# A change to a kernel

A Trainium2 kernel in Tile. Each change is traced through the code before it is run; then its result is given, and at the end why.

## The inputs

From the reference program:

~~~python
D_MODEL = 1024
BATCH = 1
SEQ = 512
DEPTH = 1
CHUNK = 64
Q_BLOCK = 128
D_A = D_MODEL // 2
N_A = 64
H_A = D_A // N_A
LORA_W = max(32, int(round(1.8 * D_A ** 0.5 / 32)) * 32)
LORA_A = max(32, int(round(1.8 * D_A ** 0.5 / 32)) * 32)
LORA_G = max(32, int(round(0.6 * D_A ** 0.8 / 32)) * 32)
LNX_EPS = 64e-5
D_B = D_MODEL // 2
HD_B = 64
H_B = D_B // HD_B
D_FF = ((8 * D_MODEL // 3 + 255) // 256) * 256
RMS_EPS = 1e-6
SHIFT_COLS = 3 * D_A + LORA_W + LORA_A + LORA_G
FOX_COLS = 3 * D_B + H_B
IN_COLS = SHIFT_COLS + FOX_COLS + 2 * D_MODEL
kernel_name = "rwkv7_fox_gated_macaron_block"
_drawn_inputs = setup_inputs
def setup_inputs(seed: int = 0) -> dict:
    key = jax.random.key(seed)
    ks = jax.random.split(key, 28)
    L = DEPTH
    f32 = jnp.float32
    def nrm(k, shape, scale):
        return jax.random.normal(k, shape, f32) * scale
    def gain(k, shape):
        return 1.0 + 0.05 * jax.random.normal(k, shape, f32)
    return {
        "x": nrm(ks[0], (BATCH, SEQ, D_MODEL), 1.0),
        "ffn1_norm": gain(ks[1], (L, D_MODEL)),
        "ffn1_w1": nrm(ks[2], (L, D_MODEL, D_FF), D_MODEL ** -0.5),
        "ffn1_w3": nrm(ks[3], (L, D_MODEL, D_FF), D_MODEL ** -0.5),
        "ffn1_w2": nrm(ks[4], (L, D_FF, D_MODEL), D_FF ** -0.5),
        "mix_norm": gain(ks[5], (L, D_MODEL)),
        "w_in": nrm(ks[6], (L, D_MODEL, IN_COLS), D_MODEL ** -0.5),
        "shift_mu": jax.random.uniform(ks[7], (L, SHIFT_COLS), f32),
        "rwkv_w0": jax.random.uniform(ks[8], (L, D_A), f32, -6.5, -1.5),
        "rwkv_w_up": nrm(ks[9], (L, LORA_W, D_A), 0.5 * LORA_W ** -0.5),
        "rwkv_a0": nrm(ks[10], (L, D_A), 0.1),
        "rwkv_a_up": nrm(ks[11], (L, LORA_A, D_A), LORA_A ** -0.5),
        "rwkv_g_up": nrm(ks[12], (L, LORA_G, D_A), LORA_G ** -0.5),
        "rwkv_k_k": 0.85 + 0.05 * jax.random.normal(ks[13], (L, D_A), f32),
        "rwkv_k_a": gain(ks[14], (L, D_A)),
        "rwkv_r_k": nrm(ks[15], (L, H_A, N_A), 0.1),
        "rwkv_lnx_g": gain(ks[16], (L, D_A)),
        "rwkv_lnx_b": nrm(ks[17], (L, D_A), 0.02),
        "rwkv_proj": nrm(ks[18], (L, D_A, D_MODEL), D_A ** -0.5),
        "fox_f_bias": 2.0 + 0.5 * jax.random.normal(ks[19], (L, H_B), f32),
        "fox_q_norm": gain(ks[20], (L, HD_B)),
        "fox_k_norm": gain(ks[21], (L, HD_B)),
        "fox_proj": nrm(ks[22], (L, D_B, D_MODEL), D_B ** -0.5),
        "w_out": nrm(ks[23], (L, D_MODEL, D_MODEL), D_MODEL ** -0.5),
        "ffn2_norm": gain(ks[24], (L, D_MODEL)),
        "ffn2_w1": nrm(ks[25], (L, D_MODEL, D_FF), D_MODEL ** -0.5),
        "ffn2_w3": nrm(ks[26], (L, D_MODEL, D_FF), D_MODEL ** -0.5),
        "ffn2_w2": nrm(ks[27], (L, D_FF, D_MODEL), D_FF ** -0.5),
        "final_norm": gain(jax.random.fold_in(key, 99), (D_MODEL,)),
    }
def setup_inputs(seed=0):
    import zlib
    import numpy as np
    out = dict(_drawn_inputs(seed))
    spreads = {}
    factors = {'rwkv_w_up': 8.0,
     'rwkv_a0': 5.371,
     'rwkv_k_k': 4.188,
     'rwkv_k_a': 3.855,
     'rwkv_lnx_g': 4.191,
     'rwkv_lnx_b': 8.0,
     'fox_q_norm': 7.86,
     'fox_k_norm': 8.0,
     'ffn2_norm': 3.047}
    for name, (base, spread) in spreads.items():
        noise = np.random.default_rng([zlib.crc32(name.encode()), seed]).standard_normal(out[name].shape)
        drawn = base * np.exp(spread * noise) if base else spread * noise
        out[name] = __import__('jax').numpy.asarray(drawn.astype(out[name].dtype))
    for name, factor in factors.items():
        out[name] = (out[name] * factor).astype(out[name].dtype)
    return out
~~~

## The kernel

This version passes the check below. Parts that the changes do not touch are left out, as marked.

~~~python
import math
from contextlib import ExitStack
import concourse.bass as bass
import concourse.tile as tile
from concourse import mybir
from concourse.masks import make_identity
from concourse._compat import with_exitstack
F32 = mybir.dt.float32
F32R = mybir.dt.float32r
BF16 = mybir.dt.bfloat16
AF = mybir.ActivationFunctionType
ALU = mybir.AluOpType
AX = mybir.AxisListType
PSUM = bass.MemoryType.PSUM
DRAM = bass.MemoryType.DRAM
P = 128
T = 512
D = 1024
KD = D // P
DFF = 2816
KF = DFF // P
DA = 512
NP = DA // P
C = 32
NC = T // C
NB = T // P
RMS_EPS = 1e-6
LNX_EPS = 64e-5
DEC = math.exp(-0.5)
PAR_FFN1, PAR_MIX, PAR_FFN2, PAR_MU = 0, 8, 16, 24
PAR_MUA, PAR_MUG = 36, 37
PAR_W0, PAR_A0, PAR_KK, PAR_KA, PAR_RK, PAR_LG, PAR_LB = 38, 42, 46, 50, 54, 58, 62
PAR_Q, PAR_K, PAR_F = 66, 67, 68
PAR_N = 69
COL_W = 3 * DA
COL_G = COL_W + 64
COL_Q = COL_W + 160
COL_KF = COL_Q + 512
COL_VF = COL_KF + 512
COL_F = COL_VF + 512
COL_GA = COL_F + 8
COL_GB = COL_GA + D
# ... lines 43 to 48 left out
    w_out, ffn2_norm, ffn2_w1, ffn2_w3, ffn2_w2, final_norm, out, dbg=None,
):
    nc = tc.nc
    dve, act, pool, pe = nc.vector, nc.scalar, nc.gpsimd, nc.tensor
    cp = ctx.enter_context(tc.tile_pool(name="cp", bufs=1))
    xp = ctx.enter_context(tc.tile_pool(name="xp", bufs=1))
    wp = ctx.enter_context(tc.tile_pool(name="wp", bufs=2))
    tp = ctx.enter_context(tc.tile_pool(name="tp", bufs=4))
    pm = ctx.enter_context(tc.tile_pool(name="pm", bufs=3, space=PSUM))
    pr = ctx.enter_context(tc.tile_pool(name="pr", bufs=3, space=PSUM))
    pf = ctx.enter_context(tc.tile_pool(name="pf", bufs=2, space=PSUM))
    dp = ctx.enter_context(tc.tile_pool(name="dp", bufs=1, space=DRAM))
    def dump(name, ap):
        if dbg is not None and name in dbg:
            nc.gpsimd.dma_start(dbg[name], ap)
    def bank(name, pool_=None):
        pool_ = pool_ or pm
        return pool_.tile([P, T], F32, tag="b", name=name)
    def tmp(name, shape=(P, T), dt=F32, tag="t", **kw):
        return tp.tile(list(shape), dt, tag=tag, name=name, **kw)
    ident = cp.tile([P, P], F32, name="ident")
    make_identity(nc, ident)
    identb = cp.tile([P, P], BF16, name="identb")
    dve.tensor_copy(identb[:], ident[:])
    ones = cp.tile([P, P], F32, name="ones")
    dve.memset(ones[:], 1.0)
    bones = cp.tile([P, P], F32, name="bones")
# ... lines 76 to 90 stand in the diff
        for j, strict in ((0, ALU.is_gt), (1, ALU.is_ge)):
            v = gmask[b * 32:(b + 1) * 32, j, :]
            pool.affine_select(out=v, in_=v, compare_op=strict, fill=0.0, base=0,
                               pattern=[[1, C]], channel_multiplier=-1)
    dmask = cp.tile([P, P], BF16, name="dmask")
    pool.memset(dmask[:], 0.0)
    pool.affine_select(out=dmask[:], in_=dmask[:], compare_op=ALU.is_ge, fill=-1e30, base=0,
                       pattern=[[-1, P]], channel_multiplier=1)
    sel = cp.tile([72, 8, P], BF16, name="sel")
    pool.memset(sel[:], 0.0)
    for b in range(3):
# ... lines 102 to 137 stand in the diff
            nc.sync.dma_start(raw[:, :, c0:c0 + src.shape[1]],
                              src.rearrange("(k p) c -> p k c", p=P))
        hi = wp.tile([P, kt, n], F32R, tag="whi", name="whi")
        lo = wp.tile([P, kt, n], F32R, tag="wlo", name="wlo")
        act.copy(hi[:], raw[:])
        dve.tensor_tensor(lo[:], raw[:], hi[:].bitcast(F32), op=ALU.subtract)
        return hi, lo
    def mm3(ps, whi, wlo, xhi, xlo, first, last):
# ... lines 146 to 151 stand in the diff
        else:
            dve.tensor_copy(dst_hi, src)
        dve.tensor_tensor(dst_lo, src, dst_hi.bitcast(F32), op=ALU.subtract)
    xctx = ExitStack()
    rtp = xctx.enter_context(tc.tile_pool(name="xr1", bufs=1, side="right"))
    xT = [rtp.tile([P, T], F32, name=f"xT{c}") for c in range(KD)]
# ... lines 158 to 164 stand in the diff
            hi = xp.tile([P, T], F32R, tag=f"xh{c}", name=f"xh{c}")
            lo = xp.tile([P, T], F32R, tag=f"xl{c}", name=f"xl{c}")
            dve.tensor_scalar(hi[:], xT[c][:], g, None, op0=ALU.mult)
# ... lines 168 to 173 stand in the diff
                act.activation(sq[:], xT[c][:], AF.Square)
                pool.tensor_tensor(s.acc[:], s.acc[:], sq[:], op=ALU.add)
            s.hi[c], s.lo[c] = hi, lo
            s.n += 1
        def finish(s):
# ... lines 179 to 203 stand in the diff
                c0 = j * P
                w1h, w1l = load_w([(0, w1[0][:, c0:c0 + P])], KD, P)
                w3h, w3l = load_w([(0, w3[0][:, c0:c0 + P])], KD, P)
                pa = bank("pa")
# ... lines 208 to 213 stand in the diff
                act.activation(sa[:], a[:], AF.Silu)
                b = tmp("fb")
                dve.tensor_tensor(b[:], pb[:], nrm.rstd[:], op=ALU.mult)
                h = tmp("fh")
                dve.tensor_tensor(h[:], b[:], sa[:], op=ALU.mult)
                hi = hp.tile([P, T], F32R, name=f"hh{j}")
                lo = hp.tile([P, T], F32R, name=f"hl{j}")
                split(hi[:], lo[:], h[:], "dve")
                hh.append(hi)
                hl.append(lo)
            for m in range(KD):
                ps = bank("pd")
                for k0, kn in ((0, 8), (8, 8), (16, 6)):
                    wh, wl = load_w([(0, w2[0][k0 * P:(k0 + kn) * P, m * P:(m + 1) * P])], kn, P)
                    for k in range(kn):
                        kk = k0 + k
                        mm3(ps[:], wh[:, k, :], wl[:, k, :], hh[kk][:], hl[kk][:], kk == 0, kk == KF - 1)
                dve.scalar_tensor_tensor(xT[m][:], ps[:], 0.5, xT[m][:], op0=ALU.mult, op1=ALU.add)
                nxt(m)
    mix = Norm(PAR_MIX)
    xsave = dp.tile([KD, P, T], F32, name="xsave")
# ... lines 235 to 242 stand in the diff
    W = w_in[0]
    def win(c0, n=P):
        return [(0, W[:, c0:c0 + n])]
    nrm2 = Norm(PAR_FFN2)
    with ExitStack() as mx:
        rp = mx.enter_context(tc.tile_pool(name="rp", bufs=1))
        sctx = ExitStack()
        sp = sctx.enter_context(tc.tile_pool(name="sp", bufs=1))
# ... lines 251 to 271 stand in the diff
        mix.cols(ps[0:96, :], wh, wl, 96)
# ... lines 273 to 316 stand in the diff
            act.activation(rn[:], rn[:], AF.Ln)
            act.activation(rn[:], rn[:], AF.Exp, scale=-0.5)
            dve.tensor_tensor(kk[:], kk[:], rn[:], op=ALU.mult)
            t = tmp("kt")
            dve.tensor_scalar(t[:], a[:], -1.0, pc(PAR_KA + p), op0=ALU.add, op1=ALU.mult)
            dve.scalar_tensor_tensor(k[:], t[:], 1.0, k[:], op0=ALU.add, op1=ALU.mult)
            ka = tmp("kka")
            pool.tensor_tensor(ka[:], kk[:], a[:], op=ALU.mult)
            BK = t2.tile([P, NC, 2, C], F32, name="BK", tag="BK", bufs=2)
            dve.tensor_tensor(BK[:, :, 0, :], ch(ka), ch(Pi), op=ALU.mult)
            dve.tensor_tensor(BK[:, :, 1, :], ch(k), ch(Pi), op=ALU.mult)
            for q in range(2):
# ... lines 329 to 345 stand in the diff
                for q in range(2):
                    s = slice(q * 64, (q + 1) * 64)
                    o = slice((1 - q) * 64, (2 - q) * 64)
                    for c in range(8):
                        cc = g * 8 + c
                        pe.matmul(gp[o, c], BK[s, cc], G[p][q][s, cc], start=True, stop=True)
                for q in range(2):
                    o = slice((1 - q) * 64, (2 - q) * 64)
                    dve.tensor_tensor(
                        G[p][q][o, g * 8:(g + 1) * 8].rearrange("p c a t -> p c (a t)"),
                        gp[o].rearrange("p c a t -> p c (a t)"),
                        gmask[o].rearrange("p a t -> p (a t)").unsqueeze(1).broadcast_to([64, 8, 2 * C]),
                        op=ALU.mult)
            for q in range(2):
                r0 = (1 - q) * 64
# ... lines 361 to 369 stand in the diff
        for t in range(1, C):
            pv = Tall[:, C * C:C * C + t * t].rearrange("p (a b) -> p a b", b=t)
# ... lines 372 to 442 stand in the diff
        nf = tmp("nf", (72, T))
        act.activation(nf[FR, :], fz[FR, :], AF.Abs)
# ... lines 445 to 453 stand in the diff
        dve.tensor_tensor(nf[FR, :], fz[FR, :], cst[0:8, :], op=ALU.subtract)
# ... lines 455 to 474 stand in the diff
        rtok = rp.tile([P, NB], F32, name="rtok")
        dve.tensor_copy(rtok[:], rtk[:, 0:NB])
        vw = [load_w([(0, W[k0 * P:(k0 + 2) * P, COL_VF:COL_VF + 512])], 2, 512) for k0 in range(0, KD, 2)]
        vt = []
        vps = [bank(f"pv{b}", q_) for b, q_ in zip(range(NB), (pm, pm, pf, pf))]
        for kg, (wh, wl) in enumerate(vw):
            for b in range(NB):
                bs = slice(b * P, (b + 1) * P)
                for k in range(2):
                    kk = kg * 2 + k
                    mm3(vps[b][:], mix.hi[kk][:, bs], mix.lo[kk][:, bs], wh[:, k, :], wl[:, k, :],
                        kk == 0, kk == KD - 1)
        for b in range(NB):
# ... lines 488 to 501 stand in the diff
                    bs = slice(b * P, n)
                    lp = pf.tile([P, T], F32, tag="b", name="lp")
# ... lines 504 to 596 stand in the diff
    with tc.tile_pool(name="fin", bufs=1) as fp:
        fg = fp.tile([P, D], F32, name="fg")
        nc.gpsimd.dma_start(fg[:], final_norm.unsqueeze(0).broadcast_to([P, D]))
        for b in range(NB):
            bs = slice(b * P, (b + 1) * P)
# ... lines 602 to 608 left out
            for g in range(2):
                sq = tmp("osq")
# ... lines 611 to 620 left out
def kernel(**inputs):
# ... lines 622 to 626 left out
    for name in _INS:
        a = np.ascontiguousarray(inputs[name])
        arrays[f"in_{name}_dram"] = a
        args.append(nc.dram_tensor(f"in_{name}_dram", a.shape, mybir.dt.from_np(a.dtype), kind="ExternalInput").ap())
# ... lines 631 to 635 left out
~~~

## The check

Each version is built for the chip and then run in the instruction-level simulator with its race detector on. The run must end, and the outputs must be finite and agree with the reference within bounds. A version can fail by a data race, a semaphore race, a deadlock, NaN or inf, wrong values, a read of memory that it has not written, or a refusal by the build. The simulator fills memory that was never written with NaN and refuses most reads of bytes that still belong to an earlier tile. Tile gives a tile its slot at its first write; tiles of one tag take their slots in the order in which the code first writes them, while other ready work may be reordered; a deadlock over slots is found when the kernel is built.

## Change 1, to the kernel above

~~~diff
--- before.py
+++ after.py
@@ -76,15 +76,14 @@
     dve.memset(bones[:], 0.0)
     dve.memset(bones[0:64, 0:64], 1.0)
     dve.memset(bones[64:128, 64:128], 1.0)
+    bonesr = cp.tile([P, P], F32R, name="bonesr")
+    dve.tensor_copy(bonesr[:], bones[:])
     epsr = cp.tile([P, 1], F32, name="epsr")
     dve.memset(epsr[:], RMS_EPS)
     epsl = cp.tile([P, 1], F32, name="epsl")
     dve.memset(epsl[:], LNX_EPS)
     onec = cp.tile([P, 1], F32, name="onec")
     dve.memset(onec[:], 1.0)
-    cmask = cp.tile([P, T], F32, name="cmask")
-    pool.memset(cmask[:], 1.0)
-    pool.memset(cmask[:].rearrange("p (c t) -> p c t", t=C)[:, :, 0:1], 0.0)
     gmask = cp.tile([P, 2, C], F32, name="gmask")
     pool.memset(gmask[:], 1.0)
     for b in range(4):
@@ -102,36 +101,6 @@
         v = sel[b * 32:b * 32 + 8]
         pool.affine_select(out=v, in_=v, compare_op=ALU.not_equal, fill=1.0, base=0,
                            pattern=[[-1, 8], [0, P]], channel_multiplier=1)
-    rows = cp.tile([PAR_N, P], F32, name="rows")
-    pool.memset(rows[:], 0.0)
-    def par_rows(r, n, ap, w=P):
-        nc.gpsimd.dma_start(rows[r:r + n, 0:w], ap.rearrange("(a b) -> a b", b=w))
-    par_rows(PAR_FFN1, 8, ffn1_norm[0])
-    par_rows(PAR_MIX, 8, mix_norm[0])
-    par_rows(PAR_FFN2, 8, ffn2_norm[0])
-    par_rows(PAR_MU, 12, shift_mu[0, 0:COL_W])
-    par_rows(PAR_MUA, 1, shift_mu[0, COL_W:COL_G], 64)
-    par_rows(PAR_MUG, 1, shift_mu[0, COL_G:COL_Q], 96)
-    for r, ap in ((PAR_W0, rwkv_w0), (PAR_A0, rwkv_a0), (PAR_KK, rwkv_k_k), (PAR_KA, rwkv_k_a),
-                  (PAR_LG, rwkv_lnx_g), (PAR_LB, rwkv_lnx_b)):
-        par_rows(r, 4, ap[0])
-    nc.gpsimd.dma_start(rows[PAR_RK:PAR_RK + 4, :], rwkv_r_k[0].rearrange("(a h) n -> a (h n)", h=2))
-    for r, ap in ((PAR_Q, fox_q_norm), (PAR_K, fox_k_norm)):
-        for h in range(2):
-            nc.gpsimd.dma_start(rows[r:r + 1, h * 64:(h + 1) * 64], ap)
-    nc.gpsimd.dma_start(rows[PAR_F:PAR_F + 1, 64:72], fox_f_bias)
-    par = cp.tile([P, PAR_N], F32, name="par")
-    ptp = bank("ptp")
-    pe.transpose(ptp[:, 0:PAR_N], rows[:], ident[0:PAR_N, 0:PAR_N])
-    dve.tensor_copy(par[:], ptp[:, 0:PAR_N])
-    dve.tensor_scalar(par[:, PAR_Q:PAR_Q + 1], par[:, PAR_Q:PAR_Q + 1], 0.125, None, op0=ALU.mult)
-    def pc(i):
-        return par[:, i:i + 1]
-    loraw = cp.tile([P, DA], F32, name="loraw")
-    nc.gpsimd.dma_start(loraw[0:32, :], rwkv_w_up[0])
-    nc.gpsimd.dma_start(loraw[32:64, :], rwkv_a_up[0])
-    gup = cp.tile([96, DA], F32, name="gup")
-    nc.gpsimd.dma_start(gup[:], rwkv_g_up[0])
     def load_w(aps, kt, n):
         raw = wp.tile([P, kt, n], F32, tag="raw", name="raw", bufs=3)
         for c0, src in aps:
@@ -146,6 +115,16 @@
         pe.matmul(ps, whi, xhi, start=first, stop=False)
         pe.matmul(ps, whi, xlo, start=False, stop=False)
         pe.matmul(ps, wlo, xhi, start=False, stop=last)
+    def ln_act(out, in_, **kw):
+        pre = act.preload_act_table_set("natural_log_exp_and_others")
+        tc.keep_in_program_order(pre)
+        tc.keep_in_program_order(act.activation(out, in_, AF.Ln, **kw))
+    def headsum(ps, src):
+        hi, lo = tmp("shi", dt=F32R), tmp("slo", dt=F32R)
+        dve.tensor_copy(hi[:], src)
+        dve.tensor_tensor(lo[:], src, hi[:].bitcast(F32), op=ALU.subtract)
+        pe.matmul(ps, bonesr[:], hi[:], start=True, stop=False)
+        pe.matmul(ps, bonesr[:], lo[:], start=False, stop=True)
     def split(dst_hi, dst_lo, src, hi_eng="act"):
         if hi_eng == "act":
             act.copy(dst_hi, src)
@@ -158,7 +137,7 @@
     class Norm:
         def __init__(s, gain):
             s.hi, s.lo, s.gain, s.n = [None] * KD, [None] * KD, gain, 0
-            s.acc = xp.tile([P, T], F32, tag="acc", name="acc")
+            s.acc = None
             s.rstd = None
         def add(s, c):
             g = pc(s.gain + c)
@@ -168,6 +147,7 @@
             dve.scalar_tensor_tensor(lo[:], xT[c][:], g, hi[:].bitcast(F32),
                                      op0=ALU.mult, op1=ALU.subtract)
             if s.n == 0:
+                s.acc = xp.tile([P, T], F32, tag="acc", name="acc", bufs=2)
                 act.activation(s.acc[:], xT[c][:], AF.Square)
             else:
                 sq = tmp("sq")
@@ -179,25 +159,60 @@
             ps = bank("ssum")
             pe.matmul(ps[:], ones[:], s.acc[:], start=True, stop=True)
             ln = tmp("rln")
-            act.activation(ln[:], ps[:], AF.Ln, bias=epsr[:, 0:1], scale=1.0 / D)
+            ln_act(ln[:], ps[:], bias=epsr[:, 0:1], scale=1.0 / D)
             s.rstd = xp.tile([P, T], F32, tag="rstd", name="rstd")
             act.activation(s.rstd[:], ln[:], AF.Exp, scale=-0.5)
         def cols(s, ps, whi, wlo, m):
             for k in range(KD):
                 mm3(ps, whi[:, k, 0:m], wlo[:, k, 0:m], s.hi[k][:], s.lo[k][:], k == 0, k == KD - 1)
+    par = cp.tile([P, PAR_N], F32, name="par")
+    def pc(i):
+        return par[:, i:i + 1]
+    g1 = rtp.tile([8, P], F32, name="g1")
+    nc.scalar.dma_start(g1[:], ffn1_norm[0].rearrange("(a b) -> a b", b=P))
+    gtp = bank("gtp")
+    pe.transpose(gtp[:, 0:8], g1[:], ident[0:8, 0:8])
+    dve.tensor_copy(par[:, 0:8], gtp[:, 0:8])
     nrm = Norm(PAR_FFN1)
     with tc.tile_pool(name="x0", bufs=1) as x0:
-        xin = x0.tile([P, NB, D], F32, name="xin")
-        for b in range(NB):
-            nc.sync.dma_start(xin[:, b, :], x[0, b * P:(b + 1) * P, :])
+        xin = [x0.tile([P, NB, D // 4], F32, name=f"xin{g}") for g in range(4)]
+        for g in range(4):
+            nc.sync.dma_start(xin[g][:], x[0, :, g * 256:(g + 1) * 256].rearrange("(b p) c -> p b c", p=P))
         for c in range(KD):
             ps = bank("xtp")
             for b in range(NB):
-                pe.transpose(ps[:, b * P:(b + 1) * P], xin[:, b, c * P:(c + 1) * P], ident[:])
+                pe.transpose(ps[:, b * P:(b + 1) * P], xin[c // 2][:, b, (c % 2) * P:(c % 2 + 1) * P], ident[:])
             act.copy(xT[c][:], ps[:])
             nrm.add(c)
-    nrm.finish()
-    def ffn(nrm, w1, w3, w2, nxt):
+    rows = rtp.tile([PAR_N, P], F32, name="rows")
+    loraw = cp.tile([P, DA], F32, name="loraw")
+    gup = cp.tile([96, DA], F32, name="gup")
+    pool.memset(rows[:], 0.0)
+    def load_params():
+        def par_rows(r, n, ap, w=P):
+            nc.sync.dma_start(rows[r:r + n, 0:w], ap.rearrange("(a b) -> a b", b=w))
+        par_rows(PAR_MIX, 8, mix_norm[0])
+        par_rows(PAR_FFN2, 8, ffn2_norm[0])
+        par_rows(PAR_MU, 12, shift_mu[0, 0:COL_W])
+        par_rows(PAR_MUA, 1, shift_mu[0, COL_W:COL_G], 64)
+        par_rows(PAR_MUG, 1, shift_mu[0, COL_G:COL_Q], 96)
+        for r, ap in ((PAR_W0, rwkv_w0), (PAR_A0, rwkv_a0), (PAR_KK, rwkv_k_k), (PAR_KA, rwkv_k_a),
+                      (PAR_LG, rwkv_lnx_g), (PAR_LB, rwkv_lnx_b)):
+            par_rows(r, 4, ap[0])
+        nc.sync.dma_start(rows[PAR_RK:PAR_RK + 4, :], rwkv_r_k[0].rearrange("(a h) n -> a (h n)", h=2))
+        for r, ap in ((PAR_Q, fox_q_norm), (PAR_K, fox_k_norm)):
+            for h in range(2):
+                nc.sync.dma_start(rows[r:r + 1, h * 64:(h + 1) * 64], ap)
+        nc.sync.dma_start(rows[PAR_F:PAR_F + 1, 64:72], fox_f_bias)
+        nc.sync.dma_start(loraw[0:32, :], rwkv_w_up[0])
+        nc.sync.dma_start(loraw[32:64, :], rwkv_a_up[0])
+        nc.sync.dma_start(gup[:], rwkv_g_up[0])
+    def place_params():
+        ptp = bank("ptp")
+        pe.transpose(ptp[:, 0:PAR_N], rows[:], ident[0:PAR_N, 0:PAR_N])
+        dve.tensor_copy(par[:, 8:PAR_N], ptp[:, 8:PAR_N])
+        dve.tensor_scalar(par[:, PAR_Q:PAR_Q + 1], par[:, PAR_Q:PAR_Q + 1], 0.125, None, op0=ALU.mult)
+    def ffn(nrm, w1, w3, w2, nxt, during=()):
         with tc.tile_pool(name="hp", bufs=1) as hp:
             hh, hl = [], []
             for j in range(KF):
@@ -208,6 +223,10 @@
                 nrm.cols(pa[:], w1h, w1l, P)
                 pb = bank("pb")
                 nrm.cols(pb[:], w3h, w3l, P)
+                if j == 0:
+                    nrm.finish()
+                if j in during:
+                    during[j]()
                 a = tmp("fa")
                 dve.tensor_tensor(a[:], pa[:], nrm.rstd[:], op=ALU.mult)
                 sa = tmp("fs")
@@ -235,8 +254,7 @@
     def mix_add(c):
         nc.gpsimd.dma_start(xsave[c], xT[c][:])
         mix.add(c)
-    ffn(nrm, ffn1_w1, ffn1_w3, ffn1_w2, mix_add)
-    mix.finish()
+    ffn(nrm, ffn1_w1, ffn1_w3, ffn1_w2, mix_add, {2: load_params, 10: place_params})
     for c in range(KD):
         dump(f"x1_{c}", xT[c][:])
     xctx.close()
@@ -251,21 +269,25 @@
         pctx = ExitStack()
         t2 = pctx.enter_context(tc.tile_pool(name="t2", bufs=1, side="right"))
         def shifted(ps, rows, mu, name, pool_=None, extra=None):
-            u = tp.tile([P, T + 1], F32, tag="u", name="u", bufs=2)
+            u = t2.tile([P, T + 1], F32, tag="u", name="u", bufs=2)
             n = extra or rows
             dve.tensor_tensor(u[0:n, 1:T + 1], ps[0:n, :], mix.rstd[0:n, :], op=ALU.mult)
             pool.memset(u[0:rows, 0:1], 0.0)
             df = tmp("df")
             pool.tensor_tensor(df[0:rows, :], u[0:rows, 0:T], u[0:rows, 1:T + 1], op=ALU.subtract)
-            o = (pool_ or t2).tile([P, T], F32, name=name, tag=name)
+            if isinstance(pool_, bass.AP):
+                o = pool_
+            else:
+                o = pool_.tile([P, T], F32, name=name, tag=name)
             dve.scalar_tensor_tensor(o[0:rows, :], df[0:rows, :], pc(mu)[0:rows, :], u[0:rows, 1:T + 1],
                                      op0=ALU.mult, op1=ALU.add)
             return o, u
         wh, wl = load_w([(0, W[:, COL_W:COL_W + 64]), (64, W[:, COL_F:COL_F + 8])], KD, 72)
         ps = bank("pl")
         mix.cols(ps[0:72, :], wh, wl, 72)
-        la, u = shifted(ps, 64, PAR_MUA, "la", extra=72)
-        fz = rp.tile([72, T], F32, name="fz")
+        mix.finish()
+        la, u = shifted(ps, 64, PAR_MUA, "la", rp, extra=72)
+        fz = la
         dve.tensor_scalar(fz[64:72, :], u[64:72, 1:T + 1], pc(PAR_F)[64:72, :], None, op0=ALU.add)
         wh, wl = load_w(win(COL_G, 96), KD, 96)
         ps = bank("pl")
@@ -273,44 +295,64 @@
         lg, _ = shifted(ps, 96, PAR_MUG, "lg", rp)
         act.activation(la[0:32, :], la[0:32, :], AF.Tanh)
         act.activation(lg[0:96, :], lg[0:96, :], AF.Sigmoid)
+        cmask = t2.tile([P, T], F32, name="cmask")
+        pool.memset(cmask[:], 1.0)
+        pool.memset(cmask[:].rearrange("p (c t) -> p c t", t=C)[:, :, 0:1], 0.0)
         G = [[sp.tile([P, NC, 2, C], F32, name=f"G{p}{q}") for q in range(2)] for p in range(NP)]
         BKe = [sp.tile([P, NC, 2, C], F32, name=f"BKe{p}") for p in range(NP)]
         PC = rp.tile([P, NP, NC], F32, name="PC")
         Ld = dp.tile([P, C, C], F32, name="Ld")
         Td = dp.tile([P, C, C], F32, name="Td")
-        vs, bons = [], []
+        V4 = rp.tile([P, NP, T], F32, name="V4")
+        vs, bons = [V4[:, p] for p in range(NP)], []
         ch = lambda t: t[:].rearrange("p (c t) -> p c t", t=C)
+        RD = sp.tile([P, 8, NP, 2, 64], F32, name="RD")
+        Tall = sp.tile([P, 2 * C * C], F32, name="Tall")
+        alt = {n: RD[:, 6 + i].rearrange("p a b c -> p (a b c)") for i, n in enumerate(("k", "r"))}
+        alt["Pi"], alt["kk"] = Tall[:, 0:T], Tall[:, T:2 * T]
+        alt["Pp"] = Tall[:, 2 * T:2 * T + NC * (C + 1)]
+        def prep(name, p, n=T):
+            if p % 2:
+                return alt[name]
+            t = t2.tile([P, n], F32, name=name, tag=name)
+            return t[:]
+        zslots = [h for g in G[3] for h in (g[:, 0:8], g[:, 8:16])] + [BKe[3][:, 0:8], BKe[3][:, 8:16]]
+        zslots = [h.rearrange("p c a t -> p (c a t)") for h in zslots] + [RD[:, 4 + i].rearrange("p a b c -> p (a b c)") for i in range(2)]
+        za = []
+        for p in range(NP):
+            za.append((zslots[2 * p], zslots[2 * p + 1]))
+            for r0, par0, o in ((0, PAR_W0, zslots[2 * p]), (32, PAR_A0, zslots[2 * p + 1])):
+                ps = bank("pz", pf)
+                pe.matmul(ps[:], loraw[r0:r0 + 32, p * P:(p + 1) * P], la[r0:r0 + 32, :], start=True, stop=True)
+                sg = act.activation(o, ps[:], AF.Sigmoid, bias=pc(par0 + p))
         for p in range(NP):
             kps = bank("pk")
             mix.cols(kps[:], *load_w(win(DA + p * P), KD, P), P)
-            k, _ = shifted(kps, P, PAR_MU + 4 + p, "k")
+            k, _ = shifted(kps, P, PAR_MU + 4 + p, "k", prep("k", p))
             rps = bank("pk")
             mix.cols(rps[:], *load_w(win(p * P), KD, P), P)
-            r, _ = shifted(rps, P, PAR_MU + p, "r")
+            r, _ = shifted(rps, P, PAR_MU + p, "r", prep("r", p))
             vps = bank("pk")
             mix.cols(vps[:], *load_w(win(2 * DA + p * P), KD, P), P)
-            v, _ = shifted(vps, P, PAR_MU + 8 + p, f"v{p}", rp)
-            vs.append(v)
-            za = []
-            for r0, par0, nm in ((0, PAR_W0, "z"), (32, PAR_A0, "a")):
-                ps = bank("pz")
-                pe.matmul(ps[:], loraw[r0:r0 + 32, p * P:(p + 1) * P], la[r0:r0 + 32, :], start=True, stop=True)
-                o = t2.tile([P, T], F32, name=nm, tag=nm)
-                act.activation(o[:], ps[:], AF.Sigmoid, bias=pc(par0 + p))
-                za.append(o)
-            cz, a = za
+            v, _ = shifted(vps, P, PAR_MU + 8 + p, f"v{p}", vs[p])
+            cz, a = za[p]
             dve.tensor_tensor_scan(cz[:], cmask[:], cz[:], initial=0.0, op0=ALU.mult, op1=ALU.add)
-            Pp = t2.tile([P, NC, C + 1], F32, name="Pp", tag="Pp")
+            Pp = prep("Pp", p, NC * (C + 1)).rearrange("p (c t) -> p c t", t=C + 1)
             pool.memset(Pp[:, :, 0:1], 1.0)
-            act.activation(Pp[:, :, 1:C + 1], ch(cz), AF.Exp, scale=-DEC)
-            Pi = t2.tile([P, T], F32, name="Pi", tag="Pi")
+            if p == 0:
+                with tc.issue_after(sg.ins):
+                    pre = act.preload_act_table_set("natural_log_exp_and_others")
+            ex = act.activation(Pp[:, :, 1:C + 1], ch(cz), AF.Exp, scale=-DEC)
+            if p == 0:
+                tc.keep_in_program_order(ex)
+            Pi = prep("Pi", p)
             act.activation(Pi[:], cz[:], AF.Exp, scale=DEC)
             pool.tensor_copy(PC[:, p, :], Pp[:, :, C])
-            kk = t2.tile([P, T], F32, name="kk", tag="kk")
+            kk = prep("kk", p)
             dve.tensor_scalar(kk[:], k[:], pc(PAR_KK + p), None, op0=ALU.mult)
             sq = tmp("ksq")
             act.activation(sq[:], kk[:], AF.Square)
-            ps = bank("pn")
+            ps = bank("pn", pf)
             pe.matmul(ps[:], bones[:], sq[:], start=True, stop=True)
             rn = tmp("krn")
             dve.tensor_scalar(rn[:], ps[:], 1e-24, None, op0=ALU.max)
@@ -329,17 +371,17 @@
                 s = slice(q * 64, (q + 1) * 64)
                 dve.scalar_tensor_tensor(G[p][q][s, :, 0, :], ch(kk)[s], -1.0, Pp[s, :, 0:C],
                                          op0=ALU.mult, op1=ALU.mult)
-                dve.tensor_tensor(G[p][q][s, :, 1, :], ch(r)[s], Pp[s, :, 1:C + 1], op=ALU.mult)
-            dve.tensor_tensor(BKe[p][:].rearrange("p c a t -> p c (a t)"),
+                pool.tensor_tensor(G[p][q][s, :, 1, :], ch(r)[s], Pp[s, :, 1:C + 1], op=ALU.mult)
+            pool.tensor_tensor(BKe[p][:].rearrange("p c a t -> p c (a t)"),
                               BK[:].rearrange("p c a t -> p c (a t)"),
                               Pp[:, :, C:C + 1].broadcast_to([P, NC, 2 * C]), op=ALU.mult)
             rk = tmp("rk")
             dve.scalar_tensor_tensor(rk[:], r[:], pc(PAR_RK + p), k[:], op0=ALU.mult, op1=ALU.mult)
-            ps = bank("pn")
+            ps = bank("pn", pf)
             pe.matmul(ps[:], bones[:], rk[:], start=True, stop=True)
             bon = rp.tile([P, T], F32, name=f"bon{p}")
             dve.tensor_tensor(bon[:], ps[:], v[:], op=ALU.mult)
-            dve.tensor_scalar(bon[:], bon[:], pc(PAR_LB + p), None, op0=ALU.add)
+            act.activation(bon[:], bon[:], AF.Identity, bias=pc(PAR_LB + p))
             bons.append(bon)
             for g in range(2):
                 gp = pr.tile([P, 8, 2, C], F32, tag="b", name="gp")
@@ -361,9 +403,9 @@
                 un = (p * 2 + q) * NC
                 nc.gpsimd.dma_start(Ld[un:un + NC].rearrange("c s t -> s c t"), G[p][q][r0:r0 + C, :, 0, :])
                 pool.memset(G[p][q][r0:r0 + C, :, 0, :], 0.0)
-        Lu = t2.tile([P, C, C], F32, name="Lu", tag="BK", bufs=2)
-        nc.gpsimd.dma_start(Lu[:], Ld[:])
-        Tall = sp.tile([P, 2 * C * C], F32, name="Tall")
+        pctx.close()
+        Lu = RD[:, 2:4].rearrange("p a b c d -> p (a b c d)").rearrange("p (s t) -> p s t", t=C)
+        nc.gpsimd.dma_start(Lu, Ld[:])
         TT = Tall[:, 0:C * C].rearrange("p (a b) -> p a b", b=C)
         pool.memset(TT, 0.0)
         pool.memset(Tall[:, 0:C * C:C + 1], 1.0)
@@ -372,71 +414,73 @@
             dve.tensor_tensor(pv, TT[:, 0:t, 0:t],
                               Lu[:, 0:t, t].unsqueeze(1).broadcast_to([P, t, t]), op=ALU.mult)
             dve.tensor_reduce(TT[:, 0:t, t], pv, axis=AX.X, op=ALU.add)
-        Tt = Tall[0:64].rearrange("p (a c t) -> p a c t", a=NP, c=NC)
         nc.gpsimd.dma_start(Td[:], TT)
+        dve.memset(Tall[:], 0.0)
+        Tb = Tall[:].rearrange("p (a c t) -> p a c t", a=2, c=NC)
         tv = Td[:].rearrange("(p q c) s t -> p q s c t", p=NP, q=2)
         for p in range(NP):
             for q in range(2):
-                nc.gpsimd.dma_start(Tt[q * C:(q + 1) * C, p], tv[p, q])
-        pctx.close()
+                o = (p // 2) * 64 + q * C
+                nc.gpsimd.dma_start(Tb[o:o + C, p % 2, :, q * C:(q + 1) * C], tv[p, q])
         def heads():
             return [(p, q) for p in range(NP) for q in range(2)]
         def half(q):
             return slice(q * 64, (q + 1) * 64)
-        Rs = [sp.tile([P, NP, 2, 64], F32, name=f"R{i}") for i in range(2)]
+        Rs, Ds = [RD[:, i] for i in range(4)], [RD[:, 4 + i] for i in range(4)]
         for q in range(2):
             pool.memset(Rs[0][half(q), :, q, :], 0.0)
-            for i in range(2):
+            for i in range(4):
                 o = (1 - q) * 64
                 pool.memset(Rs[i][o:o + 32, :, q, :], 0.0)
-        for c in range(NC):
-            R, Rn = Rs[c % 2], Rs[1 - c % 2]
-            cs = slice(c * C, (c + 1) * C)
+        def stage(c):
             vp = pr.tile([P, NP, 2, 64], F32, tag="b", name="vp")
             for p in range(NP):
-                pe.transpose(vp[0:C, p].rearrange("p a b -> p (a b)"), vs[p][:, cs], ident[:])
-            for q in range(2):
-                o = 32 + (1 - q) * 64
-                act.copy(R[o:o + 32, :, q, :], vp[0:C, :, q, :])
-            Dt = sp.tile([P, NP, 2, 64], F32, tag="Dt", name="Dt", bufs=2)
+                pe.transpose(vp[0:64, p].rearrange("p a b -> p (a b)"), vs[p][:, c * C:(c + 2) * C], ident[:])
             bp = pr.tile([P, NP, 2, 64], F32, tag="b", name="bp")
             for p in range(NP):
-                pe.transpose(bp[0:64, p].rearrange("p a b -> p (a b)"),
-                             BKe[p][:, c].rearrange("p a b -> p (a b)"), ident[:])
-            for q in range(2):
-                act.copy(Dt[half(1 - q), :, q, :], bp[0:64, :, q, :])
-                pool.tensor_tensor(Dt[half(q), :, q, :],
-                                   ident[half(q), half(q)].unsqueeze(1).broadcast_to([64, NP, 64]),
-                                   PC[half(q), :, c:c + 1].broadcast_to([64, NP, 64]), op=ALU.mult)
-            xps = pr.tile([P, NP, 64], F32, tag="b", name="xps")
+                pe.transpose(bp[:, p].rearrange("p a b -> p (a b)"),
+                             BKe[p][:, c:c + 2].rearrange("p c a b -> p (c a b)"), ident[:])
+            for j in range(2):
+                Rj, Dj = Rs[(c + j) % 4], Ds[(c + j) % 4]
+                for q in range(2):
+                    o = 32 + (1 - q) * 64
+                    act.copy(Rj[o:o + 32, :, q, :], vp[j * C:(j + 1) * C, :, q, :])
+                    act.copy(Dj[half(1 - q), :, q, :], bp[half(j), :, q, :])
+                    pool.tensor_tensor(Dj[half(q), :, q, :],
+                                       ident[half(q), half(q)].unsqueeze(1).broadcast_to([64, NP, 64]),
+                                       PC[half(q), :, c + j:c + j + 1].broadcast_to([64, NP, 64]), op=ALU.mult)
+        stage(0)
+        for c in range(NC):
+            R, Rn, Dt = Rs[c % 4], Rs[(c + 1) % 4], Ds[c % 4]
+            cs = slice(c * C, (c + 1) * C)
+            xps = pr.tile([P, 2, 64], F32, tag="b", name="xps")
             for p, q in heads():
-                pe.matmul(xps[q * C:(q + 1) * C, p, :], G[p][q][:, c, 0, :], R[:, p, q, :], start=True, stop=True)
-            Xs = sp.tile([64, NP, 64], F32, tag="Xs", name="Xs", bufs=2)
-            dve.tensor_copy(Xs[:], xps[0:64])
-            ups = pr.tile([P, NP, 64], F32, tag="b", name="ups")
-            for p, q in heads():
-                o = (1 - q) * 64
-                pe.matmul(ups[o:o + 32, p, :], Tt[q * C:(q + 1) * C, p, c, :], Xs[q * C:(q + 1) * C, p, :],
-                          start=True, stop=True)
-            dve.tensor_copy(R[64:96, :, 0, :], ups[64:96])
-            act.copy(R[0:32, :, 1, :], ups[0:32])
+                o = (p // 2) * 64 + q * C
+                pe.matmul(xps[o:o + C, p % 2, :], G[p][q][:, c, 0, :], R[:, p, q, :], start=True, stop=True,
+                          tile_position=(0, o))
+            Xs = sp.tile([P, 2, 64], F32, tag="Xs", name="Xs", bufs=2)
+            dve.tensor_copy(Xs[:], xps[:])
+            ups = pr.tile([P, 2, 64], F32, tag="b", name="ups")
+            for p in range(NP):
+                h = half(p // 2)
+                pe.matmul(ups[h, p % 2, :], Tb[h, p % 2, c, :], Xs[h, p % 2, :], start=True, stop=True)
+            for i in range(2):
+                dve.tensor_copy(R[64:96, 2 * i:2 * i + 2, 0, :], ups[64 * i:64 * i + 32])
+                act.copy(R[0:32, 2 * i:2 * i + 2, 1, :], ups[64 * i + 32:64 * i + 64])
             if c + 1 < NC:
                 sps = pr.tile([P, NP, 64], F32, tag="b", name="sps")
                 for p, q in heads():
                     pe.matmul(sps[half(q), p, :], Dt[:, p, q, :], R[:, p, q, :], start=True, stop=True)
                 dve.tensor_copy(Rn[0:64, :, 0, :], sps[0:64])
                 act.copy(Rn[64:128, :, 1, :], sps[64:128])
+            if c % 2 == 0 and c + 2 < NC:
+                stage(c + 2)
             yps = pr.tile([P, NP, C], F32, tag="b", name="yps")
             for p, q in heads():
                 pe.matmul(yps[half(q), p, :], R[:, p, q, :], G[p][q][:, c, 1, :], start=True, stop=True)
-            for p in range(NP):
-                if p % 2:
-                    act.copy(vs[p][:, cs], yps[:, p, :])
-                else:
-                    dve.tensor_copy(vs[p][:, cs], yps[:, p, :])
+            dve.tensor_copy(V4[:, :, cs], yps[:])
         for p in range(NP):
-            dump(f"y_{p}", vs[p][:])
-        sctx.close()
+            dump(f"y_{p}", vs[p])
         fctx = ExitStack()
         t2 = fctx.enter_context(tc.tile_pool(name="fx", bufs=1, side="right"))
         FR = slice(64, 72)
@@ -445,9 +489,7 @@
         act.activation(nf[FR, :], nf[FR, :], AF.Exp, scale=-1.0)
         act.activation(nf[FR, :], nf[FR, :], AF.Ln, bias=onec[FR, 0:1])
         dve.scalar_tensor_tensor(nf[FR, :], fz[FR, :], 0.0, nf[FR, :], op0=ALU.min, op1=ALU.subtract)
-        fone = tmp("fone", (72, T))
-        pool.memset(fone[FR, :], 1.0)
-        dve.tensor_tensor_scan(fz[FR, :], fone[FR, :], nf[FR, :], initial=0.0, op0=ALU.mult, op1=ALU.subtract)
+        dve.tensor_tensor_scan(fz[FR, :], ones[FR, 0:1].broadcast_to([8, T]), nf[FR, :], initial=0.0, op0=ALU.mult, op1=ALU.subtract)
         cst = rp.tile([72, T], BF16, name="cst")
         pool.memset(cst[:], 0.0)
         dve.tensor_copy(cst[0:8, :], fz[FR, :])
@@ -455,20 +497,24 @@
         dve.tensor_copy(cst[32:40, :], nf[FR, :])
         dve.tensor_tensor(nf[FR, :], nf[FR, :], cst[32:40, :], op=ALU.subtract)
         dve.tensor_copy(cst[64:72, :], nf[FR, :])
-        def qk(c0, par0, name):
-            o = t2.tile([P, T], F32, tag="qk", name=name, bufs=4)
-            ps = bank("pq")
-            mix.cols(ps[:], *load_w(win(c0), KD, P), P)
-            dve.tensor_tensor(o[:], ps[:], mix.rstd[:], op=ALU.mult)
-            sq = tmp("qsq")
-            act.activation(sq[:], o[:], AF.Square)
-            p2 = bank("pq2")
-            pe.matmul(p2[:], bones[:], sq[:], start=True, stop=True)
-            rn = tmp("qrn")
-            act.activation(rn[:], p2[:], AF.Ln, bias=epsr[:, 0:1], scale=1.0 / 64)
-            act.activation(rn[:], rn[:], AF.Exp, scale=-0.5)
-            dve.scalar_tensor_tensor(o[:], o[:], pc(par0), rn[:], op0=ALU.mult, op1=ALU.mult)
-            return o
+        def load_qk(p):
+            both = []
+            for c0, par0 in ((COL_Q, PAR_Q), (COL_KF, PAR_K)):
+                o = t2.tile([P, T], F32, tag="qk", name=f"qk{p}", bufs=6)
+                ps = bank("pq")
+                mix.cols(ps[:], *load_w(win(c0 + p * P), KD, P), P)
+                dve.tensor_tensor(o[:], ps[:], mix.rstd[:], op=ALU.mult)
+                both.append((o, par0))
+            for o, par0 in both:
+                sq = tmp("qsq")
+                act.activation(sq[:], o[:], AF.Square)
+                ps = bank("pq2")
+                headsum(ps[:], sq[:])
+                rn = tmp("qrn")
+                act.activation(rn[:], ps[:], AF.Ln, bias=epsr[:, 0:1], scale=1.0 / 64)
+                act.activation(rn[:], rn[:], AF.Exp, scale=-0.5)
+                dve.scalar_tensor_tensor(o[:], o[:], pc(par0), rn[:], op0=ALU.mult, op1=ALU.mult)
+            qks[p] = (both[0][0], both[1][0])
         rtk = pf.tile([P, T], F32, tag="b", name="rtk")
         for b in range(NB):
             pe.matmul(rtk[:, b:b + 1], mix.rstd[0:1, b * P:(b + 1) * P], ones[0:1, 0:1], start=True, stop=True)
@@ -488,14 +534,23 @@
             o = t2.tile([P, T], F32, name=f"vt{b}")
             dve.tensor_scalar(o[:], vps[b][:], rtok[:, b:b + 1], None, op0=ALU.mult)
             vt.append(o)
+        gsave = dp.tile([2, KD, P, T], F32, name="gsave")
+        def gate(m):
+            for i, c0 in enumerate((COL_GA, COL_GB)):
+                ps = bank("pgt")
+                mix.cols(ps[:], *load_w(win(c0 + m * P), KD, P), P)
+                g = xp.tile([P, T], F32, tag="acc", name="gs", bufs=2)
+                dve.tensor_tensor(g[:], ps[:], mix.rstd[:], op=ALU.mult)
+                nc.sync.dma_start(gsave[i, m], g[:])
         yb = []
+        qks = {}
+        load_qk(0)
+        load_qk(1)
         for p in range(NP):
-            qp = qk(COL_Q + p * P, PAR_Q, f"q{p}")
-            kp = qk(COL_KF + p * P, PAR_K, f"k{p}")
+            qp, kp = qks[p]
             ops_ = bank("po")
             for q in range(2):
                 h = 2 * p + q
-                pts = []
                 mx_ = tp.tile([P, 2 * NB], F32, tag="mx", name="mx", bufs=2)
                 for b in range(NB):
                     n = (b + 1) * P
@@ -504,93 +559,103 @@
                     pe.matmul(lp[:, 0:n], qp[half(q), bs], kp[half(q), 0:n], start=True, stop=False)
                     pe.matmul(lp[:, 0:n], sel[:, h, :], cst[:, 0:n], start=False, stop=False)
                     pe.matmul(lp[:, bs], identb[:], dmask[:], start=False, stop=True)
-                    dve.tensor_reduce(mx_[:, b:b + 1], lp[:, 0:n], axis=AX.X, op=ALU.max)
-                    dve.tensor_scalar(mx_[:, b:b + 1], mx_[:, b:b + 1], -1.0, None, op0=ALU.mult)
-                    pt = t2.tile([P, T], F32, tag="pt", name="pt", bufs=3)
-                    act.activation(pt[:, 0:n], lp[:, 0:n], AF.Exp, bias=mx_[:, b:b + 1],
-                                   accum_out=mx_[:, NB + b:NB + b + 1])
-                    dve.reciprocal(mx_[:, NB + b:NB + b + 1], mx_[:, NB + b:NB + b + 1])
-                    dve.tensor_scalar(pt[:, 0:n], pt[:, 0:n], mx_[:, NB + b:NB + b + 1], None, op0=ALU.mult)
-                    pts.append(pt)
-                for sb in range(NB):
+                    mb, sb_ = mx_[:, b:b + 1], mx_[:, NB + b:NB + b + 1]
+                    dve.tensor_reduce(mb, lp[:, 0:n], axis=AX.X, op=ALU.max)
+                    dve.tensor_scalar(mb, mb, -1.0, None, op0=ALU.mult)
+                    pt = t2.tile([P, T], F32, tag="pt", name="pt", bufs=2)
+                    act.activation(pt[:, 0:n], lp[:, 0:n], AF.Exp, bias=mb, accum_out=sb_)
+                    dve.reciprocal(sb_, sb_)
+                    dve.tensor_scalar(pt[:, 0:n], pt[:, 0:n], sb_, None, op0=ALU.mult)
                     tpp = pf.tile([P, T], F32, tag="b", name="tpp")
-                    for b in range(sb, NB):
-                        pe.transpose(tpp[:, b * P:(b + 1) * P], pts[b][:, sb * P:(sb + 1) * P], ident[:])
+                    for k in range(b + 1):
+                        pe.transpose(tpp[:, k * P:(k + 1) * P], pt[:, k * P:(k + 1) * P], ident[:])
                     tr = t2.tile([P, T], F32, tag="tr", name="tr", bufs=2)
-                    act.copy(tr[:, sb * P:T], tpp[:, sb * P:T])
-                    pe.matmul(ops_[half(q), sb * P:T], vt[sb][:, h * 64:(h + 1) * 64], tr[:, sb * P:T],
-                              start=sb == 0, stop=sb == NB - 1)
-            o = rp.tile([P, T], F32, name=f"yb{p}")
+                    act.copy(tr[:, 0:n], tpp[:, 0:n])
+                    for k in range(b + 1):
+                        pe.matmul(ops_[half(q), bs], vt[k][:, h * 64:(h + 1) * 64], tr[:, k * P:(k + 1) * P],
+                                  start=k == 0, stop=k == b)
+            o = t2.tile([P, T], F32, name=f"yb{p}", tag="qk", bufs=6)
             act.copy(o[:], ops_[:])
             yb.append(o)
             dump(f"o_{p}", o[:])
+            gate(2 * p)
+            if p + 2 < NP:
+                load_qk(p + 2)
+            gate(2 * p + 1)
+        sctx.close()
+        mp = mx.enter_context(tc.tile_pool(name="mp", bufs=1))
+        def pair_tiles(i):
+            return (mp.tile([P, T], F32R, name=f"sh{i}", tag=f"sh{i}"),
+                    mp.tile([P, T], F32R, name=f"sl{i}", tag=f"sl{i}"))
+        def gated(i, m, wt, y):
+            g = mp.tile([P, T], F32, tag="g", name="g", bufs=2)
+            nc.sync.dma_start(g[:], gsave[i, m])
+            if i == 1 and m >= 2:
+                with tc.issue_after(last.ins):
+                    act.activation(g[:], g[:], AF.Sigmoid)
+            else:
+                act.activation(g[:], g[:], AF.Sigmoid)
+            wh, wl = load_w([(0, wt[0][:, m * P:(m + 1) * P])], NP, P)
+            ps = bank("ppj")
+            for k in range(NP):
+                mm3(ps[:], wh[:, k, :], wl[:, k, :], y[k][0][:], y[k][1][:], k == 0, k == NP - 1)
+            return g, ps
+        ya = []
+        last = None
+        for p in range(NP):
+            y = vs[p]
+            ps = bank("pg", pr)
+            headsum(ps[:], y)
+            dve.scalar_tensor_tensor(y, ps[:], -1.0 / 64, y, op0=ALU.mult, op1=ALU.add)
+            sq = tmp("ysq")
+            act.activation(sq[:], y, AF.Square)
+            ps = bank("pg", pr)
+            headsum(ps[:], sq[:])
+            rn = tmp("yrn")
+            if p == 0:
+                ln_act(rn[:], ps[:], bias=epsl[:, 0:1], scale=1.0 / 64)
+            else:
+                act.activation(rn[:], ps[:], AF.Ln, bias=epsl[:, 0:1], scale=1.0 / 64)
+            last = act.activation(rn[:], rn[:], AF.Exp, scale=-0.5)
+            dve.tensor_tensor(y, y, rn[:], op=ALU.mult)
+            dve.scalar_tensor_tensor(y, y, pc(PAR_LG + p), bons[p][:], op0=ALU.mult, op1=ALU.add)
+            ps = bank("pg", pr)
+            pe.matmul(ps[:], gup[:, p * P:(p + 1) * P], lg[0:96, :], start=True, stop=True)
+            dve.tensor_tensor(y, y, ps[:], op=ALU.mult)
+            dump(f"ya_{p}", y)
+            hi = mp.tile([P, T], F32R, name=f"yah{p}")
+            lo = mp.tile([P, T], F32R, name=f"yal{p}")
+            split(hi[:], lo[:], y)
+            ya.append((hi, lo))
+        ybs = [pair_tiles(p) for p in range(NP)]
+        for p in range(NP):
+            split(ybs[p][0][:], ybs[p][1][:], yb[p][:])
         fctx.close()
         rtp = ctx.enter_context(tc.tile_pool(name="xr2", bufs=1, side="right"))
         xT[:] = [rtp.tile([P, T], F32, name=f"xS{c}") for c in range(KD)]
         for c in range(KD):
             nc.gpsimd.dma_start(xT[c][:], xsave[c])
-        mp = mx.enter_context(tc.tile_pool(name="mp", bufs=1))
-        yah, yal, ybh, ybl = [], [], [], []
-        for p in range(NP):
-            hi = mp.tile([P, T], F32R, name=f"ybh{p}")
-            lo = mp.tile([P, T], F32R, name=f"ybl{p}")
-            split(hi[:], lo[:], yb[p][:])
-            ybh.append(hi)
-            ybl.append(lo)
-        for p in range(NP):
-            y = vs[p]
-            ps = bank("pg")
-            pe.matmul(ps[:], bones[:], y[:], start=True, stop=True)
-            dve.scalar_tensor_tensor(y[:], ps[:], -1.0 / 64, y[:], op0=ALU.mult, op1=ALU.add)
-            sq = tmp("ysq")
-            act.activation(sq[:], y[:], AF.Square)
-            ps = bank("pg")
-            pe.matmul(ps[:], bones[:], sq[:], start=True, stop=True)
-            rn = tmp("yrn")
-            act.activation(rn[:], ps[:], AF.Ln, bias=epsl[:, 0:1], scale=1.0 / 64)
-            act.activation(rn[:], rn[:], AF.Exp, scale=-0.5)
-            dve.tensor_tensor(y[:], y[:], rn[:], op=ALU.mult)
-            dve.scalar_tensor_tensor(y[:], y[:], pc(PAR_LG + p), bons[p][:], op0=ALU.mult, op1=ALU.add)
-            ps = bank("pg")
-            pe.matmul(ps[:], gup[:, p * P:(p + 1) * P], lg[0:96, :], start=True, stop=True)
-            dve.tensor_tensor(y[:], y[:], ps[:], op=ALU.mult)
-            dump(f"ya_{p}", y[:])
-            hi = mp.tile([P, T], F32R, name=f"yah{p}")
-            lo = mp.tile([P, T], F32R, name=f"yal{p}")
-            split(hi[:], lo[:], y[:])
-            yah.append(hi)
-            yal.append(lo)
-        mh, ml = [], []
+        mb = []
         for m in range(KD):
-            ms = slice(m * P, (m + 1) * P)
-            gates = []
-            for c0, nm in ((COL_GA, "ga"), (COL_GB, "gb")):
-                ps = bank("pgt")
-                mix.cols(ps[:], *load_w(win(c0 + m * P), KD, P), P)
-                g = tmp(nm)
-                dve.tensor_tensor(g[:], ps[:], mix.rstd[:], op=ALU.mult)
-                act.activation(g[:], g[:], AF.Sigmoid)
-                gates.append(g)
-            for g, wt, yh, yl in ((gates[0], rwkv_proj, yah, yal), (gates[1], fox_proj, ybh, ybl)):
-                wh, wl = load_w([(0, wt[0][:, ms])], NP, P)
-                ps = bank("ppj")
-                for k in range(NP):
-                    mm3(ps[:], wh[:, k, :], wl[:, k, :], yh[k][:], yl[k][:], k == 0, k == NP - 1)
-                dve.tensor_tensor(g[:], ps[:], g[:], op=ALU.mult)
-            pool.tensor_tensor(gates[0][:], gates[0][:], gates[1][:], op=ALU.add)
-            hi = mp.tile([P, T], F32R, name=f"mh{m}")
-            lo = mp.tile([P, T], F32R, name=f"ml{m}")
-            split(hi[:], lo[:], gates[0][:])
-            mh.append(hi)
-            ml.append(lo)
+            g, ps = gated(1, m, fox_proj, ybs)
+            o = mp.tile([P, T], F32, name=f"mb{m}")
+            dve.tensor_tensor(o[:], ps[:], g[:], op=ALU.mult)
+            mb.append(o)
+        ms = []
+        for m in range(KD):
+            g, ps = gated(0, m, rwkv_proj, ya)
+            dve.tensor_tensor(g[:], ps[:], g[:], op=ALU.mult)
+            pool.tensor_tensor(mb[m][:], mb[m][:], g[:], op=ALU.add)
+            t = pair_tiles(m)
+            split(t[0][:], t[1][:], mb[m][:])
+            ms.append(t)
         for m in range(KD):
             wh, wl = load_w([(0, w_out[0][:, m * P:(m + 1) * P])], KD, P)
             ps = bank("pw")
             for k in range(KD):
-                mm3(ps[:], wh[:, k, :], wl[:, k, :], mh[k][:], ml[k][:], k == 0, k == KD - 1)
+                mm3(ps[:], wh[:, k, :], wl[:, k, :], ms[k][0][:], ms[k][1][:], k == 0, k == KD - 1)
             dve.tensor_tensor(xT[m][:], ps[:], xT[m][:], op=ALU.add)
             nrm2.add(m)
-    nrm2.finish()
     for c in range(KD):
         dump(f"x2_{c}", xT[c][:])
     ffn(nrm2, ffn2_w1, ffn2_w3, ffn2_w2, lambda m: None)
~~~

### Trace

1. Hunks in order.
- Constants: adds `bonesr` (F32R); `cmask` moves to `t2`.
- `rows`, `par`, `loraw`, `gup` loads move into `load_params` and `place_params`; `par[:, 0:8]` comes from `g1`.
- New `ln_act`, `headsum` (two tag "t" tiles, one PSUM group).
- Tag `acc` gets bufs=2; `finish()` moves into `ffn` at j == 0; `xin` becomes four tiles.
- `shifted`: `u` in `t2`; `fz = la`; `mix.finish()` after the first `cols`.
- New `V4`, `RD` [P,8,NP,2,64], earlier `Tall`; `alt` and `zslots` alias G[3], BKe[3], RD, Tall; `pz`, `pn` move to `pf`; two multiplies move to GpSimd.
- `Lu` in RD[:, 2:4]; block layout `Tb`; four Rs and Ds; `stage`; new `xps`, `ups` layouts.
- FoX: broadcast scan input, `load_qk` (tag qk, bufs=6), `gate` into DRAM `gsave`, per-block PV matmuls.
- Tail: `gated`, `pair_tiles`, `mb`, `ya` in `mp`.

2. Is `par` written before each read? `nrm.add` reads columns 0..7, written by `par[:, 0:8]`. `place_params` at j=10 writes 8..68, before `mix_add`. The `ptp` bank arrives while `pa`, `pb` are live: three of `pm`'s three slots. `ssum` at j=0 also makes three; `ln` releases it without needing `pa`. Closed.

3. Tags `rstd` and `acc`. `mix.rstd` takes the slot after the last ffn1 read of `nrm.rstd`; `nrm2.rstd` after the last `gate`. `acc` order: nrm, mix, sixteen `gs`, nrm2. Each is released by `finish` or the `gsave` DMA. No cycle.

4. Do aliases get overwritten while needed? `zslots` 0..3 are G[3][0], G[3][1] halves (p=0,1), 4..5 are BKe[3] halves (p=2), 6..7 are RD[:,4], RD[:,5] (p=3). Each has 8·2·32 = 512 elements. G[3] and BKe[3] are rewritten only in trip p=3, whose `cz`, `a` are in RD. `alt` k, r sit in RD[:,6], RD[:,7]; Pi is Tall 0..512, kk 512..1024, Pp 1024..1552 of 2048. These serve p=1 and p=3 only. `Lu` (RD[:,2:4], 1024 elements) and `memset(TT)` follow the loop. Tile orders accesses inside one tile. Closed.

5. `fz = la`: `shifted` writes rows 0..63, `tensor_scalar` writes 64..71 from `u[64:72]`, written with `extra=72`. The scan's `ones[FR, 0:1]` starts at partition 64 like `nf[FR]`. Fine.

6. GpSimd operands: `r`, `Pp`, `BK`, `G`, `BKe`, `PC` are all SBUF. Legal.

7. Coverage of R. For q=0, rows 0..63 hold state, 64..95 U, 96..127 V; q=1 mirrors it. All four U regions are zeroed after the `Lu` reads. `stage(0)` fills V and D for 0 and 1. At c=0 `stage(2)` writes Rs[2], Rs[3], Ds[2], Ds[3]; at c=2 `stage(4)` writes Rs[0], Rs[1], whose last readers were chunks 0 and 1. The last call, c=12, is `stage(14)`: columns 448..512, BKe chunks 14..15, in range. It reads `vs` columns of chunks c+2, c+3, while `V4[:, :, cs]` has overwritten chunks up to c only. D is fully written per head: 64 rows from `bp[half(j)]`, 64 from the diagonal.

8. Values of the chunk step. `xps[o:o+32, p%2]` with o = 0, 32, 64, 96 fills all 128 partitions in both column halves; the tile column equals the output start. `Tb[o:o+C, p%2, :, q*C:(q+1)*C]` has 64 columns per chunk (2048/32), zero off the diagonal after `dve.memset(Tall)`. So `ups[h, p%2]` has q=0 in its first 32 rows, q=1 in the next, and the copies to `R[64:96, 2i:2i+2, 0]` and `R[0:32, 2i:2i+2, 1]` match p = 2i, 2i+1.

9. Do the `ups` matmuls collide in the bank? `ups` is one `pr` tile. p=0,1 read operands at partitions 0..63 and write output partitions 0..63. p=2,3 read 64..127 and write 64..127. Two row tiles write one bank with only queue order. The Trainium skill, "PSUM — Partial Sum Buffer", quotes the vendor that different row tiles cannot access one bank at once, while its measured collision is for one bank × quadrant, and for two different engines different quadrants of a bank run clean. Here the row tiles occupy quadrants 0,1 and 2,3. In the earlier version too, each row tile (rows 0 and 32) had its own output quadrant. The per-quadrant rule closes this, with some risk if the detector checks by bank.

10. `pz` matmuls: rows 0 and 32, each with its own `pf` tile, so separate banks. `pf` has two slots; each sigmoid frees one.

11. `pr` slots (three). Trip c=0: xps, ups, sps, vp, bp, yps. `vp` can take the slot of xps once it is released (Xs copy), `bp` that of ups, `yps` that of sps. All those readers come earlier in code. `vp`'s readers write Rs[2], Rs[3], waiting on nothing later. No cycle.

12. PV accumulation. In `ops_[half(q), bs]`, block b's group runs k=0..b and ends before block b+1's `start=True`. That start clears bits, not data, so finished columns survive. q=0 and q=1 use separate quadrants.

13. Tag qk, six slots. Order: q0,k0,q1,k1 (4), yb0 (5), q2 (6), k2 takes q0's freed slot; live: q1,k1,yb0,q2,k2 = 5. Then yb1 (6), pair 1 released, q3,k3: yb0,yb1,q2,k2,q3,k3 = 6. yb2 needs a slot: q2's readers are the p=2 logits, earlier in code. yb3 likewise. It fits exactly.

14. Tag "t", four slots. In `load_qk`: sq, shi, slo, rn; the next sq waits on the first sq, released by `headsum`. `nf` precedes them and is done after `cst`. The `ya` loop: shi, slo, sq, shi, slo, rn, each waiting only on earlier readers.

15. `pair_tiles` tags sh0..sh3 have one slot. `ybs` is last read by `gated(1, 7)`, before `ms` writes them. `issue_after(last.ins)` points at an instruction earlier in code, and it does not depend on `g`. `keep_in_program_order` links run forward in code order; their exact edges the Trainium skill does not say.

16. Space in KiB, recurrence and FoX phase. cp about 8; xp 32+4+2 = 38; wp 12+8+8 = 28; tp 8; rp la 2, lg 2, V4 8, bon 8, cst 1, PC = 21.5; sp G 32, BKe 16, RD 16, Tall 8, Xs 1 = 73; fx qk 12, vt 8, pt 4, tr 4 = 28. Sum about 204.5, within 5 KiB of about 208. In bytes: cp 512+256+512+512+512+96+256+256+2048+288+2048+2048 = 9344; xp 38912; wp 28672; tp 8192+64; rp 21824; sp 74752; fx 28672. Total 210432 against about 212992: 2.5 KiB spare, correcting the estimate to 205.5. Prep phase `t2`: u 4160, cmask 2048, four tiles 8192, Pp 2112, BK 8192 = 24704, less than fx. Tail: mp 4+16+32+16 = 68 KiB, below sp's 73; xr2 (16) follows `fctx.close()`. Omitted lines could add tiles.

17. Weighing. No step reached a certain fault. The riskiest access is the `ups` write from two row tiles, closed by `h = half(p // 2)` giving disjoint quadrants. Next come the 2.5 KiB margin and the new ordering helpers. The forecast is a pass.

Verdict before the run: it passes the check (chance of passing: 62 in 100).

### Result

The version passed the check.

## Why change 1 passed

A near version failed with a data race:

~~~text
PsumBankConflict: PSUM bank conflict (core 0): PE WRITE(ups_3761) and the earlier PE WRITE(ups_3761) both use PSUM bank 4, partitions 0-31, and nothing orders them: the earlier instruction is PE instruction #2476 and engine PE is only synchronized with PE instructions through #2471. PSUM collision: two Tensor Engine matmuls from different row tiles (stationary operands at SBUF partitions 0 and 64, tiling mode 64x64) write the same PSUM bank quadrant (partitions 0-63 and 0-63) without ordering. The PE array runs different row tiles of one tiling mode concurrently; on trn2 this is NRT error 1004 (PSUM_COLLISION) at 4 or more fp32 columns per matmul and silently wrong sums at 1-2 columns.
[cut]
~~~

From that version to this one:

~~~diff
--- before.py
+++ after.py
@@ -461,10 +461,11 @@
             Xs = sp.tile([P, 2, 64], F32, tag="Xs", name="Xs", bufs=2)
             dve.tensor_copy(Xs[:], xps[:])
-            ups = pr.tile([P, NP, 64], F32, tag="b", name="ups")
+            ups = pr.tile([P, 2, 64], F32, tag="b", name="ups")
             for p in range(NP):
                 h = half(p // 2)
-                pe.matmul(ups[0:64, p, :], Tb[h, p % 2, c, :], Xs[h, p % 2, :], start=True, stop=True)
-            dve.tensor_copy(R[64:96, :, 0, :], ups[0:32])
-            act.copy(R[0:32, :, 1, :], ups[32:64])
+                pe.matmul(ups[h, p % 2, :], Tb[h, p % 2, c, :], Xs[h, p % 2, :], start=True, stop=True)
+            for i in range(2):
+                dve.tensor_copy(R[64:96, 2 * i:2 * i + 2, 0, :], ups[64 * i:64 * i + 32])
+                act.copy(R[0:32, 2 * i:2 * i + 2, 1, :], ups[64 * i + 32:64 * i + 64])
             if c + 1 < NC:
                 sps = pr.tile([P, NP, 64], F32, tag="b", name="sps")
~~~

The version holds at the place where it could most easily have broken: the four `ups` matmuls of each chunk. They share one `pr` tile, so one bank, and their operands `Tb[h, p % 2, c, :]` and `Xs[h, p % 2, :]` start at partition 0 for p = 0, 1 and at 64 for p = 2, 3: two row tiles, ordered only by the queue.

The deciding rule is in the message and in the Trainium skill, "PSUM — Partial Sum Buffer": two TensorE writes from different row tiles of one tiling mode into one bank × quadrant, with nothing ordering them, collide.

The output `ups[h, p % 2, :]` with `h = half(p // 2)` keeps it right. Row tile 0 writes partitions 0-63, row tile 64 writes 64-127, so no quadrant is shared. The near version wrote `ups[0:64, p, :]` for every p, and its message names exactly that: two writes of `ups_3761`, stationary operands at 0 and 64, both on partitions 0-63 of bank 4. Separate columns per p did not protect it. The kernel before the change was protected the same way, by `ups[o:o + 32, p, :]` with o = 64 or 0.

The vendor sentence quoted in that skill page bars row tiles by whole bank, wider than the message's quadrant; the chip is not run.

The trace in hindsight. Step 9 decided it: `h = half(p // 2)` gives each row tile its own quadrants.

Step 16 has one small slip: "rp 21824". The printed `rp` tiles are `la` 2048, `lg` 2048, `V4` 8192, four `bon` 8192, `cst` 1024, `PC` 256 and `rtok` padded to 32, which give 21792 bytes. The margin stays about 2.5 KiB. The `cp` sum of 9344 bytes and the `mp` sum of 68 KiB stand on recount. 

The result settles three doubts: the detector checks by quadrant, the space fits, and the ordering helpers close no cycle. Steps 15 and 16 rested on unseen helper edges and an approximate limit.

To carry over. When a change makes matmuls of one tiling mode whose operands start at different partitions (different row tiles) write one PSUM tile with nothing ordering them, list each matmul's output partitions and check that no 32-partition quadrant of the bank is shared between row tiles; different columns do not separate them.
